# Reordering the front phase: first weight loads and splits, memory key and value projections, and the row norm of x

A Trainium2 kernel in Tile, reviewed for correctness before it was run.

## The reference

~~~python
import jax, jax.numpy as jnp
from jax import lax
import numpy as np
D_MODEL = 1024
BATCH = 1
SEQ = 512
DEPTH = 1
CHUNK = 64
Q_BLOCK = 128
N_MEM = 256
EPS = 1e-6
GLA_HEADS = 4
GLA_DK = D_MODEL // 16
GLA_DV = D_MODEL // 8
GLA_LOWRANK = 16
GLA_TAU = 16.0
FOX_HEADS = 8
FOX_DH = D_MODEL // 16
MEM_HEADS = 4
MEM_DH = D_MODEL // 8
D_FF = 4 * D_MODEL
N_BRANCH = 3
GLA_K = GLA_HEADS * GLA_DK
GLA_V = GLA_HEADS * GLA_DV
FOX_W = FOX_HEADS * FOX_DH
MEM_W = MEM_HEADS * MEM_DH
PROJ_SIZES = (GLA_K, GLA_K, GLA_V, GLA_V, GLA_LOWRANK, FOX_W, FOX_W, FOX_W, FOX_HEADS, MEM_W, N_BRANCH * D_MODEL)
D_IN = 2 * GLA_K + 2 * GLA_V + GLA_LOWRANK + 3 * FOX_W + FOX_HEADS + MEM_W + N_BRANCH * D_MODEL
kernel_name = "hybrid_gla_fox_memory_gated_block"
def rmsnorm(x, g):
    xf = x.astype(jnp.float32)
    r = lax.rsqrt(jnp.mean(xf * xf, axis=-1, keepdims=True) + EPS)
    return (xf * r).astype(x.dtype) * g
def split_cols(t, sizes):
    offs = np.cumsum(np.array(sizes))[:-1].tolist()
    return jnp.split(t, offs, axis=-1)
def gla_chunk_causal(q, k, v, log_a):
    B, S, H, DK = q.shape
    DV = v.shape[-1]
    N = S // CHUNK
    f32 = jnp.float32
    qc = q.reshape(B, N, CHUNK, H, DK).astype(f32)
    kc = k.reshape(B, N, CHUNK, H, DK).astype(f32)
    vc = v.reshape(B, N, CHUNK, H, DV).astype(f32)
    b = jnp.cumsum(log_a.reshape(B, N, CHUNK, H, DK).astype(f32), axis=2)
    b_last = b[:, :, -1:]
    e_pos = jnp.exp(b)
    e_neg = jnp.exp(-b)
    q_pos = qc * e_pos
    a_causal = jnp.einsum('bnthd,bnshd->bnhts', q_pos, kc * e_neg)
    a_anti = jnp.einsum('bnthd,bnshd->bnhts', qc * e_neg, kc * e_pos)
    t_idx = jnp.arange(CHUNK)
    lower = t_idx[:, None] >= t_idx[None, :]
    attn = jnp.where(lower, a_causal, a_anti)
    o_intra = jnp.einsum('bnhts,bnshv->bnthv', attn, vc)
    chunk_kv = jnp.einsum('bnshd,bnshv->bnhdv', kc * jnp.exp(b_last - b), vc)
    chunk_decay = jnp.exp(b_last[:, :, 0])
    def step(state, inp):
        kv, dec = inp
        return state * dec[..., None] + kv, state
    init = jnp.zeros((B, H, DK, DV), f32)
    _, prev = lax.scan(step, init, (jnp.moveaxis(chunk_kv, 1, 0), jnp.moveaxis(chunk_decay, 1, 0)))
    prev = jnp.moveaxis(prev, 0, 1)
    o_inter = jnp.einsum('bnthd,bnhdv->bnthv', q_pos, prev)
    return (o_intra + o_inter).reshape(B, S, H, DV).astype(v.dtype)
def forgetting_attention(q, k, v, log_f):
    B, S, H, Dh = q.shape
    nb = S // Q_BLOCK
    scale = Dh ** -0.5
    F = jnp.cumsum(log_f.astype(jnp.float32), axis=1).transpose(0, 2, 1)
    kh = k.transpose(0, 2, 1, 3)
    vh = v.transpose(0, 2, 1, 3)
    qb = q.reshape(B, nb, Q_BLOCK, H, Dh).transpose(1, 0, 3, 2, 4)
    Fq = F.reshape(B, H, nb, Q_BLOCK).transpose(2, 0, 1, 3)
    k_pos = jnp.arange(S)
    def block(args):
        qi, Fi, i = args
        s = jnp.einsum('bhqd,bhkd->bhqk', qi, kh).astype(jnp.float32) * scale
        s = s + Fi[..., None] - F[:, :, None, :]
        q_pos = i * Q_BLOCK + jnp.arange(Q_BLOCK)
        mask = k_pos[None, :] <= q_pos[:, None]
        p = jax.nn.softmax(jnp.where(mask, s, -jnp.inf), axis=-1)
        return jnp.einsum('bhqk,bhkd->bhqd', p.astype(vh.dtype), vh)
    out = lax.map(block, (qb, Fq, jnp.arange(nb)))
    return out.transpose(1, 0, 3, 2, 4).reshape(B, S, H, Dh)
def memory_attention(q, mk, mv):
    scale = q.shape[-1] ** -0.5
    s = jnp.einsum('bshd,bmhd->bhsm', q, mk).astype(jnp.float32) * scale
    p = jax.nn.softmax(s, axis=-1)
    return jnp.einsum('bhsm,bmhd->bshd', p.astype(mv.dtype), mv)
def setup_inputs(seed: int = 0) -> dict:
    key = jax.random.key(seed)
    ks = jax.random.split(key, 20)
    f32 = jnp.float32
    def nrm(k, shape, fan_in):
        return jax.random.normal(k, shape, f32) * (fan_in ** -0.5)
    def gain(k, shape):
        return 1.0 + 0.02 * jax.random.normal(k, shape, f32)
    L = DEPTH
    return {
        "x": jax.random.normal(ks[0], (BATCH, SEQ, D_MODEL), f32),
        "mem": jax.random.normal(ks[1], (BATCH, N_MEM, D_MODEL), f32),
        "g_mix": gain(ks[2], (L, D_MODEL)),
        "w_in": nrm(ks[3], (L, D_MODEL, D_IN), D_MODEL),
        "w_alpha_up": nrm(ks[4], (L, GLA_LOWRANK, GLA_K), GLA_LOWRANK),
        "b_alpha": 0.02 * jax.random.normal(ks[5], (L, GLA_K), f32),
        "b_forget": jax.random.uniform(ks[6], (L, FOX_HEADS), f32, 1.0, 5.0),
        "g_gla_head": gain(ks[7], (L, GLA_HEADS, GLA_DV)),
        "g_mem": gain(ks[8], (L, D_MODEL)),
        "w_mem_kv": nrm(ks[9], (L, D_MODEL, 2 * MEM_W), D_MODEL),
        "w_gla_o": nrm(ks[10], (L, GLA_V, D_MODEL), GLA_V),
        "w_fox_o": nrm(ks[11], (L, FOX_W, D_MODEL), FOX_W),
        "w_mem_o": nrm(ks[12], (L, MEM_W, D_MODEL), MEM_W),
        "w_out": nrm(ks[13], (L, D_MODEL, D_MODEL), D_MODEL),
        "g_ffn": gain(ks[14], (L, D_MODEL)),
        "w_ff1": nrm(ks[15], (L, D_MODEL, D_FF), D_MODEL),
        "w_ff2": nrm(ks[16], (L, D_FF, D_MODEL), D_FF),
        "g_final": gain(ks[17], (D_MODEL,)),
    }
def reference(x, mem, g_mix, w_in, w_alpha_up, b_alpha, b_forget, g_gla_head, g_mem, w_mem_kv,
              w_gla_o, w_fox_o, w_mem_o, w_out, g_ffn, w_ff1, w_ff2, g_final):
    B, S, D = x.shape
    M = mem.shape[1]
    h = x
    for l in range(DEPTH):
        u = rmsnorm(h, g_mix[l])
        proj = u @ w_in[l]
        (gq, gk, gv, gg, ga, fq, fk, fv, ff, mq, gates) = split_cols(proj, PROJ_SIZES)
        log_a = jax.nn.log_sigmoid(ga @ w_alpha_up[l] + b_alpha[l]) / GLA_TAU
        o_gla = gla_chunk_causal(
            gq.reshape(B, S, GLA_HEADS, GLA_DK) * (GLA_DK ** -0.5),
            gk.reshape(B, S, GLA_HEADS, GLA_DK),
            gv.reshape(B, S, GLA_HEADS, GLA_DV),
            log_a.reshape(B, S, GLA_HEADS, GLA_DK))
        o_gla = rmsnorm(o_gla, g_gla_head[l]) * jax.nn.silu(gg.reshape(B, S, GLA_HEADS, GLA_DV))
        y_gla = o_gla.reshape(B, S, GLA_V) @ w_gla_o[l]
        log_f = jax.nn.log_sigmoid(ff + b_forget[l])
        o_fox = forgetting_attention(
            fq.reshape(B, S, FOX_HEADS, FOX_DH),
            fk.reshape(B, S, FOX_HEADS, FOX_DH),
            fv.reshape(B, S, FOX_HEADS, FOX_DH),
            log_f)
        y_fox = o_fox.reshape(B, S, FOX_W) @ w_fox_o[l]
        mkv = rmsnorm(mem, g_mem[l]) @ w_mem_kv[l]
        mk, mv = jnp.split(mkv, 2, axis=-1)
        o_mem = memory_attention(
            mq.reshape(B, S, MEM_HEADS, MEM_DH),
            mk.reshape(B, M, MEM_HEADS, MEM_DH),
            mv.reshape(B, M, MEM_HEADS, MEM_DH))
        y_mem = o_mem.reshape(B, S, MEM_W) @ w_mem_o[l]
        gt = jax.nn.sigmoid(gates.reshape(B, S, N_BRANCH, D))
        merged = gt[:, :, 0] * y_gla + gt[:, :, 1] * y_fox + gt[:, :, 2] * y_mem
        h = h + merged @ w_out[l]
        u2 = rmsnorm(h, g_ffn[l])
        h = h + jnp.square(jax.nn.relu(u2 @ w_ff1[l])) @ w_ff2[l]
    return rmsnorm(h, g_final)
_drawn_inputs = setup_inputs
def setup_inputs(seed=0):
    import zlib
    import numpy as np
    out = dict(_drawn_inputs(seed))
    spreads = {}
    factors = {'g_mix': 3.76,
     'b_alpha': 8.0,
     'g_gla_head': 23.076,
     'g_mem': 8.0,
     'g_ffn': 11.998,
     'g_final': 8.231}
    for name, (base, spread) in spreads.items():
        noise = np.random.default_rng([zlib.crc32(name.encode()), seed]).standard_normal(out[name].shape)
        drawn = base * np.exp(spread * noise) if base else spread * noise
        out[name] = __import__('jax').numpy.asarray(drawn.astype(out[name].dtype))
    for name, factor in factors.items():
        out[name] = (out[name] * factor).astype(out[name].dtype)
    return out
~~~

## The kernel before

This version passed the check below.

Parts that the change does not touch are left out, as marked.

~~~python
from contextlib import ExitStack, contextmanager
from functools import partial
from itertools import chain, islice
import concourse.bass as bass
import concourse.tile as tile
from concourse import mybir
from concourse._compat import with_exitstack
F32 = mybir.dt.float32
F32R = mybir.dt.float32r
U8 = mybir.dt.uint8
BF16 = mybir.dt.bfloat16
AF = mybir.ActivationFunctionType
ALU = mybir.AluOpType
AX = mybir.AxisListType
P = 128
D = 1024
S = 512
M = 256
KT = D // P
NT = S // P
NF = 32
EPS = 1e-6
NEG = -1e30
LINE = 128
OFF = {"gq": 0, "gk": 256, "gv": 512, "gg": 1024, "ga": 1536, "fq": 1552, "fk": 2064,
       "fv": 2576, "ff": 3088, "mq": 3096, "gate_gla": 3608, "gate_fox": 4632, "gate_mem": 5656}
def chunk_list():
    L = []
    L += [("T", "w_mem_kv", P * j) for j in range(4)]
    L += [("N", "w_mem_kv", 2 * j, 512) for j in range(4)]
    L += [("G",)]
    L += [("T", "w_in", OFF["fq"]), ("T", "w_in", OFF["fk"])]
# ... lines 33 to 52 left out
def hybrid_block(ctx, tc, chunks, wst, xT, memT, xN, cols, gffn, gfin, wup, cst, out):
    nc = tc.nc
    PSUM = bass.MemoryType.PSUM
    index = {c: i for i, c in enumerate(chunks)}
    uid = [0]
    def nm(s):
        uid[0] += 1
        return f"{s}_{uid[0]}"
    cp = ctx.enter_context(tc.tile_pool(name="const", bufs=1))
    wp = ctx.enter_context(tc.tile_pool(name="weights", bufs=3))
    pmm = ctx.enter_context(tc.tile_pool(name="pmm", bufs=4, space=PSUM))
    pa = ctx.enter_context(tc.tile_pool(name="pa", bufs=4, space=PSUM))
    dram = ctx.enter_context(tc.tile_pool(name="dram", bufs=1, space=bass.MemoryType.DRAM))
    def pool(name, side=None, bufs=1):
        return tc.tile_pool(name=name, bufs=bufs, side=side, reuse_waits="tile")
    def mmt(shape=None):
        return pmm.tile(shape or [P, 512], F32, tag="mm", name=nm("mm"))
    def at_(shape=None):
        return pa.tile(shape or [P, 512], F32, tag="a", name=nm("a"))
    def f(ap):
        return ap.bitcast(F32)
    cst_s = cp.tile([P, 6 * P], F32, name="cst_s")
    cols_s = cp.tile([P, 32], F32, name="cols_s")
    msk_s = cp.tile([P, 256], U8, name="msk_s")[:, :64]
    wup_s = cp.tile([P, 264], F32, name="wup_s")
    ident, ones, tri, tri64 = (cst_s[:, i * P:(i + 1) * P] for i in range(4))
    cmask = cst_s[:, 4 * P:5 * P]
    mhalf = cst_s[:, 5 * P + 64:6 * P]
    gmix, gmem, ghead, ones_row = cols_s[:, 0:8], cols_s[:, 8:16], cols_s[:, 16:20], cols_s[:, 20:21]
    def small(pool_, n, tag, name=None, bufs=1):
        return pool_.tile([P, LINE], F32, tag=tag, name=name or nm(tag), bufs=bufs)[:, :n]
    tsum = {(n, q): dram.tile([2 if q else 1, P, 1024], F32, name=f"T{n}_{q}") for q in range(4) for n in (1, 2, 3, 4)}
    def sum_ops():
        for q in range(4):
            for n, src, add in ((1, "11", 0), (3, "12", 0), (1, "12", 1), (3, "22", 1), (2, 1, 0), (2, "22", 1), (4, 2, 0),
                                (4, "21", 1)):
                i = index["F", q, 0 if q else 1, src] if isinstance(src, str) else None
                yield tsum[n, q], tsum[src, q] if i is None else wst[i:i + (2 if q else 1)], add
    sums = sum_ops()
    chunk_n = [0]
    def next_sum(after):
        chunk_n[0] += 1
        op = next(sums, None) if chunk_n[0] > 8 else None
        if op is not None:
            to, src, add_ = op
            if add_:
                d = nc.gpsimd.dma_start(to, src, accum_op=ALU.add, max_dma_last_dim=8192)
            else:
                d = nc.gpsimd.dma_start(to, src)
            tc.add_manual_dep(d.ins, after.name, mybir.DependencyInfo(mybir.DependencyClass.Sync, mybir.DependencyReason.DATA),
                              reason="pace")
    def load_w(key, eng=None):
        i = index[key]
        raw = wp.tile([P, 1024], F32, tag="raw", name=nm("raw"))
        (eng or nc.sync).dma_start(raw, wst[i])
        return raw
    def split_w(raw):
        hi = wp.tile([P, 1024], F32R, tag="hi", name=nm("whi"))
        lo = wp.tile([P, 1024], F32R, tag="lo", name=nm("wlo"))
        cast = nc.scalar.copy(hi, raw)
        nc.vector.tensor_tensor(lo, raw, f(hi), op=ALU.subtract)
        next_sum(cast.ins)
        return hi, lo
    def get_w(key):
        return split_w(load_w(key))
    def mm3(ps, lh, ll, rh, rl, start, stop):
        nc.tensor.matmul(ps, lh, rh, start=start, stop=False)
        nc.tensor.matmul(ps, lh, rl, start=False, stop=False)
        nc.tensor.matmul(ps, ll, rh, start=False, stop=stop)
    def gT(key, rhi, rlo, evac, n=S, mk=mmt):
        hi, lo = (t.rearrange("p (k c) -> p k c", k=KT) for t in (get_w(key) if isinstance(key[0], str) else key))
        ps = mk()
        for k in range(KT):
# ... lines 126 to 128 left out
            yield
    def gN(keys, lhs, nt, mk, evac, tail=1, get=None):
        pss = [mk() if mk else None for _ in range(nt)]
        n = len(keys)
        steps = [[j] for j in range(n - tail)] + [list(range(n - tail, n))]
        for js in steps:
            ws = {j: [t.rearrange("p (k c) -> p k c", k=2) for t in (get or get_w)(keys[j])] for j in js}
            for t in range(nt):
                pss[t] = pss[t] or mmt()
                for j in js:
                    for kk in range(2):
                        k = 2 * j + kk
                        a, b = lhs(k, slice(t * P, (t + 1) * P))
                        mm3(pss[t], a, b, ws[j][0][:, kk, :], ws[j][1][:, kk, :], k == 0, k == 2 * n - 1)
                        if k == 2 * n - 1:
# ... lines 144 to 149 left out
    def weave(steps, *gens):
        fill = chain(*gens)
        for units, *fns in steps:
            for st in fns:
                st()
            run(islice(fill, units))
        run(fill)
    def of(hi, lo):
        return lambda k, sl: (hi[:, k, sl], lo[:, k, sl])
    def split(hi, lo, src):
        nc.scalar.copy(hi, src)
        return nc.vector.tensor_tensor(lo, src, f(hi), op=ALU.subtract).ins
    @contextmanager
    def in_order():
# ... lines 164 to 168 left out
        for i in traced[start:]:
            if i.engine in (nc.scalar.engine, nc.vector.engine, nc.tensor.engine):
                if i.engine in ends:
                    tc.add_manual_dep(i, ends[i.engine].name,
                                      mybir.DependencyInfo(mybir.DependencyClass.NoSync, mybir.DependencyReason.DATA),
                                      reason="in_order")
                ends[i.engine] = i
    def sq_col(pool_, src, n, k, acc, tag):
        if k == 0:
            nc.scalar.activation(acc, src[:, 0, :], AF.Square)
        else:
            sq = pool_.tile([P, n], F32, tag=f"{tag}_sq", name=nm("sq"), bufs=3)
            nc.scalar.activation(sq, src[:, k, :], AF.Square)
            nc.vector.tensor_tensor(acc, acc, sq, op=ALU.add)
    def rms_cols(pool_, acc, n):
        ps = at_()
        for t in range(n // P):
            nc.tensor.matmul(ps[:, t:t + 1], acc[:, t * P:(t + 1) * P], ones[:, 0:1], start=True, stop=True)
        return rsqrt(pool_, ps[:, :n // P], 1.0 / D, n // P)
    def rsqrt(pool_, ss, inv, n):
        ms = pool_.tile([P, n], F32, tag="ms", name=nm("ms"), bufs=2)
        r = pool_.tile([P, n], F32, tag="rr", name=nm("rr"), bufs=2)
        nc.vector.tensor_scalar(ms, ss, inv, EPS, op0=ALU.mult, op1=ALU.add)
        nc.gpsimd.tensor_tensor(r, ms, mhalf[:, :n], op=ALU.pow)
        return r
    def bcast_rows(pool_, r, n, rb, bufs=4):
        ps = at_()
        for t in range(n // P):
            dg = pool_.tile([P, P], F32, tag="dg", name=nm("dg"), bufs=bufs)
            nc.scalar.mul(dg, ident, r[:, t:t + 1])
            nc.tensor.matmul(ps[:, t * P:(t + 1) * P], ones, dg, start=True, stop=True)
        yield
        nc.scalar.copy(rb, ps[:, :n])
    kvst = ExitStack()
    gst = ExitStack()
    ofst = ExitStack()
    up = ctx.enter_context(pool("u"))
    uhi = up.tile([P, KT, S], F32R, tag="uhi", name="uhi")
    ulo = up.tile([P, KT, S], F32R, tag="ulo", name="ulo")
# ... lines 208 to 210 left out
    la = gp.tile([P, NT, 256], F32, name="la")
    gkT = [gp.tile([P, S], F32, name=f"gkT{j}") for j in range(2)]
    gqT = [gp.tile([P, S], F32, name=f"gqT{j}") for j in range(2)]
    both = gp.tile([P, 1024], F32R, tag="gv", name="both")
    sg = [gp.tile([P, S], F32, name=f"sg{j}") for j in range(4)]
    dct = gp.tile([P, 5 * S], F32, name="dct")
    dcs = gp.tile([P, 2 * LINE], F32, name="dcs")
    ofh = [ofp.tile([P, S], F32R, name=f"ofh{j}") for j in range(4)]
    ofl = [ofp.tile([P, S], F32R, name=f"ofl{j}") for j in range(4)]
    mkh = kvp.tile([P, 4, M], F32R, name="mkh")
    mkl = kvp.tile([P, 4, M], F32R, name="mkl")
    mvh = kvp.tile([P, 2, 512], F32R, name="mvh")
    mvl = kvp.tile([P, 2, 512], F32R, name="mvl")
    with pool("front") as fp:
        rxb = sg[3]
        xr = fp.tile([P, KT, S], F32, name="xr")
        FIRST_W = [chunks[j] for j in range(8)] + [("G",), ("T", "w_in", OFF["fq"]), ("T", "w_in", OFF["fk"])]
        raws, ready, loads = {}, {}, {}
        def first_load(i, n=1):
            late = i in (3, 4, 7, 10)
            raws[i] = (fp if late else wp).tile([P, 1024], F32, tag="lead" if late else "raw", name=nm("raw"),
                                                bufs=2 if late else 3)
            for j in range(n):
                sl = slice(j * 1024 // n, (j + 1) * 1024 // n)
                loads[i] = (nc.scalar if n > 1 and j in (1, 2) else nc.sync).dma_start(raws[i][:, sl], wst[index[FIRST_W[i]]][:, sl]).ins
                if n > 1:
                    yield
        def first_high(i, n=1, j=0):
            if i not in ready:
                ready[i] = [wp.tile([P, 1024], F32R, tag=g, name=nm(g)) for g in ("hi", "lo")]
            sl = slice(j * 1024 // n, (j + 1) * 1024 // n)
            cast = nc.scalar.copy(ready[i][0][:, sl], raws[i][:, sl])
            if i > 4:
                next_sum(cast.ins)
        def first_low(i, n=1, j=0):
            sl = slice(j * 1024 // n, (j + 1) * 1024 // n)
            nc.vector.tensor_tensor(ready[i][1][:, sl], raws[i][:, sl], f(ready[i][0][:, sl]), op=ALU.subtract)
        def first_split(i, n=1, j=0):
            first_high(i, n, j)
            first_low(i, n, j)
        def first_w(i):
            run(first_load(i))
            first_split(i)
        get_plain = get_w
        def get_first(key):
            return ready[FIRST_W.index(key)]
        get_w = get_first
        mxh = fp.tile([P, KT, M], F32R, name="mxh")
        mxl = fp.tile([P, KT, M], F32R, name="mxl")
        xacc = dct[:, :S]
        warm = fp.tile([P, 1], F32, name="warm")
        nc.vector.memset(warm, 0.0)
        wz = fp.tile([P, 512], BF16, name="wz")
        nc.gpsimd.memset(wz, 0.0)
        ps = at_()
        for _ in range(11):
            nc.tensor.matmul(ps, wz[:, :P], wz, start=True, stop=True)
        kv = {}
        def mem_in(k):
            return sg[k // 2][:, k % 2 * M:k % 2 * M + M] if k < 6 else dct[:, 4 * S + (k - 6) * M:4 * S + (k - 5) * M]
        def mk_raw(h):
            return gkT[h // 2][:, (h % 2) * M:(h % 2) * M + M]
        def mk_proj(h):
            return gT(("T", "w_mem_kv", P * h), mxh, mxl, lambda ps: kv.update({h: ps}), n=M)
        def mk_take(h):
            nc.scalar.copy(mk_raw(h), kv[h][:, :M])
        def x_squares(*ks):
            for k in ks:
                sq_col(fp, xr, S, k, xacc, "x")
        with in_order():
            nc.scalar.activation(warm, warm, AF.Exp)
            nc.scalar.dma_start(cols_s, cols)
            quarters = first_load(0, 4)
            for j in range(4):
                to = sg[j] if j < 3 else dct[:, 4 * S:5 * S]
                nc.sync.dma_start(to.rearrange("p (k t) -> p k t", k=2), memT[:, 2 * j:2 * j + 2])
                next(quarters)
            def x_load(j):
                nc.sync.dma_start(xr[:, 2 * j:2 * j + 2], xT[:, 2 * j:2 * j + 2])
            run(first_load(1), first_load(2))
            x_load(0)
            run(first_load(3))
            for j in range(1, 4):
                x_load(j)
            nc.sync.dma_start(cst_s[:, :2 * P], cst[:, :2 * P])
            nc.sync.dma_start(cst_s[:, 5 * P:], cst[:, 5 * P:])
            run(first_load(4))
            for k in range(KT):
                m = mem_in(k)
                nc.scalar.mul(mxh[:, k, :], m, gmem[:, k:k + 1])
                nc.vector.scalar_tensor_tensor(mxl[:, k, :], m, gmem[:, k:k + 1], f(mxh[:, k, :]),
                                               op0=ALU.mult, op1=ALU.subtract)
                if k % 2 == 0:
                    first_split(0, 4, k // 2)
            first_split(1, 2, 0)
            first_split(1, 2, 1)
            first_split(2)
            x_squares(0, 1)
            run(mk_proj(0))
            first_split(3)
            x_squares(2, 3)
            run(mk_proj(1))
            x_squares(4, 5, 6, 7)
            run(mk_proj(2))
            mk_take(0)
            mk_take(1)
            first_split(4)
            run(mk_proj(3))
            rx = rms_cols(fp, xacc, S)
            first_w(5)
            mk_take(2)
            mk_take(3)
            mv = gN([("N", "w_mem_kv", 2 * j, 512) for j in range(4)], of(mxh, mxl), 2, mmt,
                    lambda t, ps: kv.update({("v", t): ps}))
            for i in (6, 7):
                run(first_load(i))
            g_raw = load_w(("G",))
            for i in (9, 10):
                run(first_load(i))
            run(islice(mv, 6))
            put = bcast_rows(fp, rx, S, rxb)
            next(put)
            first_high(6)
            first_high(7)
            run(put)
            first_low(6)
            run(islice(mv, 6))
            with tc.issue_after(loads[7]):
                nc.sync.dma_start(cst_s[:, 2 * P:5 * P], cst[:, 2 * P:5 * P])
                nc.sync.dma_start(wup_s, wup)
            ends = {}
            def x_high(k):
                nc.vector.scalar_tensor_tensor(xr[:, k, :], xr[:, k, :], gmix[:, k:k + 1], rxb, op0=ALU.mult, op1=ALU.mult)
                ends[0] = nc.scalar.copy(uhi[:, k, :], xr[:, k, :]).ins
            def x_low(k):
                ends[1] = nc.vector.tensor_tensor(ulo[:, k, :], xr[:, k, :], f(uhi[:, k, :]), op=ALU.subtract).ins
            x_high(0)
            x_high(1)
            first_low(7)
            run(mv)
            x_low(0)
            raw3, w3 = (t.rearrange("p (k c) -> p k c", k=KT) for t in (g_raw, both))
            nc.scalar.copy(both, g_raw)
            low = slice(64, P)
            nc.vector.tensor_tensor(w3[:, :, low], raw3[:, :, low], f(w3[:, :, low]), op=ALU.subtract)
            first_high(9)
            x_high(2)
            x_low(1)
            first_low(9)
            x_high(3)
            x_low(2)
            first_split(10)
            for k in range(4, KT):
                x_high(k)
                x_low(k - 1)
            x_low(KT - 1)
            for t in range(2):
                nc.scalar.copy(gqT[t], kv["v", t])
        u_ends = ends[0], ends[1]
        get_w = get_plain
    def proj(c, evac, mk=mmt):
        return gT(("T", "w_in", c), uhi, ulo, evac, mk=mk)
    def gla_g(pool_, j):
        def evac(ps):
            tt = pool_.tile([P, S], F32, tag="tt", name=nm("tt"))
# ... lines 376 to 379 left out
    def v_chunks(c, evac):
        return gN([("N", "w_in", 2 * j, c) for j in range(4)], of(uhi, ulo), NT, mmt, evac)
    with pool("fox") as xp:
        gaT = dct[:, 1056:1056 + S]
# ... lines 384 to 391 left out
        lf = xp.tile([P, NT, 8], F32, name="lf")
        ab = dct[:, :1056].rearrange("p (t c) -> p t c", t=NT)
        Fc = xp.tile([P, NT, 8], F32, name="Fc")
        off = xp.tile([P, NT, 8], F32, name="off")
        abf = ab.rearrange("p t c -> p (t c)")
        nF = abf[:32, :P]
        dF = dram.tile([8, 8, P], F32, name="dF")
        SLOTS = ((0, 6), (1, 3), (2, 4), (5, None))
        def decay_logs():
# ... lines 401 to 406 left out
            nc.scalar.activation(ab, ab, AF.Exp, scale=-1.0)
            ln = nc.scalar.activation(ab, ab, AF.Ln, bias=1.0).ins
            nc.vector.tensor_tensor(lf, lf, ab[:, :, 256:], op=ALU.subtract)
            return ln, nc.vector.tensor_tensor(la, la, ab[:, :, :256], op=ALU.subtract).ins
        def decay_sums():
            ps = at_()
# ... lines 413 to 432 left out
        V = xp.tile([P, NT, 8, 64], F32, name="V")
        PT = [xp.tile([P, 1280], F32, name=f"PT{e}") for e in range(2)]
        Pts = [[xp.tile([P, P * (i + 1)], F32, name=f"P{e}{i}") for i in range(NT)] for e in range(2)]
        QK = {}
        half = [slice(64 * e, 64 * e + 64) for e in range(2)]
        def fox_pair(j):
            Q, K = QK[j] = [[xp.tile([P, S], F32R, tag=f"{a}{b}", name=nm(a), bufs=2) for b in "hl"] for a in "QK"]
# ... lines 440 to 451 left out
        def fox_rows(j):
            live["F", j] = []
            for e in range(2):
                h = 2 * j + e
                F = xp.tile([P, 8, P], F32, tag="nFb", name=nm("nFb"), bufs=4)
                nc.scalar.dma_start(F[:, :7, :], dF[h:h + 1, :7, :].to_broadcast([P, 7, P]))
                diag = F[:, 2:8, :].rearrange("p (a b) c -> p a b c", a=2)[:, :, 0:2, :]
                m = cmask.rearrange("p (a b c) -> p a b c", a=1, b=1).to_broadcast([P, 2, 2, P])
                nc.gpsimd.tensor_tensor(diag, diag, m, op=ALU.add)
                live["F", j].append(F)
            live["s", j] = [[xp.tile([P, NT], F32, tag=f"{n}{e}", name=nm(n), bufs=2) for n in ("mx", "rs", "ri")]
                            for e in range(2)]
        def fox_scores(j):
# ... lines 465 to 467 left out
            for i in range(2):
                fox_soft(j, i, [b[:, i, :] for b in low])
            for i, mk in ((2, at_), (3, mmt)):
                pss = [mk() for _ in range(2)]
                fox_part(j, i, pss)
                fox_soft(j, i, pss)
        def fox_part(j, i, pss):
            (qh, ql), (kh, kl) = QK[j]
            w = max(P * (i + 1), 256)
            sl = slice(i * P, (i + 1) * P)
            for a, (q, k) in enumerate(((qh, kh), (qh, kl), (ql, kh))):
                for e in range(2):
# ... lines 480 to 500 left out
        def fox_turns():
            last = at_([P, 2, 256])
            for e in range(2):
                Ps, pt, mk = Pts[e], PT[e], mmt if e else at_
                b0, b1 = mk(), mk()
                for i in range(NT):
# ... lines 507 to 525 left out
        def gla_q(j):
            return proj(OFF["gq"] + P * j, lambda ps: nc.scalar.mul(gqT[j], ps, 0.125))
        def gla_k(j):
            return proj(OFF["gk"] + P * j, lambda ps: nc.scalar.copy(gkT[j], ps))
        def mem_split():
            own = xp.tile([P, 4, M], F32, tag="nFb", name="memsum", bufs=4)
            acc, rmb = own[:, 0, :], own[:, 3, :]
            for k in range(KT):
                if k == 0:
                    nc.scalar.activation(acc, mem_in(0), AF.Square)
                else:
                    sq = own[:, 1 + k % 2, :]
                    nc.scalar.activation(sq, mem_in(k), AF.Square)
                    nc.vector.tensor_tensor(acc, acc, sq, op=ALU.add)
            yield
            rm = rms_cols(xp, acc, M)
            yield
            run(bcast_rows(xp, rm, M, rmb, 2))
# ... lines 544 to 553 left out
        with tc.issue_after(u_ends[0]), tc.issue_after(u_ends[1]):
            run(*lead)
            fv = v_chunks(OFF["fv"], v_evac)
            run(islice(fv, 4))
            z_end = decay_logs()
            run(islice(fv, 10))
            nc.vector.tensor_copy(msk_s, cst_s[:, 5 * P:5 * P + 64])
        decay_sums()
        mem = mem_split()
        with tc.issue_after(z_end[0]), tc.issue_after(z_end[1]):
            next(mem)
        run(islice(fv, 4))
        decay_rows()
        next(mem)
        run(fv)
        pair = fox_pair(1)
        run(islice(pair, 6))
        run(mem)
        run(pair)
# ... lines 573 to 584 left out
    keep.tile([P, 112], F32, name="edge_pad")
    Y = keep.tile([P, NT, D], F32, name="Y")
    mst = ExitStack()
    omp = mst.enter_context(pool("omem", side="right"))
    om = omp.tile([P, KT, S], F32R, tag="om", name="om")
    def y_out(wo, lhs, to):
        for c in range(2):
            yield from gN([("N", wo, 2 * j, 512 * c) for j in range(2)], lhs, NT, mmt,
                          lambda t, ps, c=c: nc.scalar.copy(to[:, t, 512 * c:512 * c + 512], ps))
    gs = {}
    NC = 8
# ... lines 596 to 613 left out
    with pool("mematt") as ap:
        sc = float(P) ** -0.5
        st = {}
        def mem_q(h):
            def evac(ps):
                st["q", h] = [ap.tile([P, S], F32R, tag=g, name=nm(g), bufs=2) for g in ("qh", "ql")]
                split(*st["q", h], ps)
            return proj(OFF["mq"] + P * h, evac, at_)
        def mem_scores(h):
            qh, ql = st["q", h]
            mx = ap.tile([P, NT], F32, tag="mx", name=nm("mx"), bufs=2)
            rs = ap.tile([P, NT], F32, tag="rs", name=nm("rs"), bufs=2)
            ri = ap.tile([P, NT], F32, tag="ri", name=nm("ri"), bufs=2)
            if h == 0:
                ap.tile([P, LINE - 48], F32, name="stat_pad")
            Pm = st["p", h] = ap.tile([P, NT, M], F32, tag="Pm", name=nm("Pm"), bufs=2)
            for g in range(2):
                ps = at_([P, 2, M])
                for i in range(2):
                    sl = slice((2 * g + i) * P, (2 * g + i + 1) * P)
                    mm3(ps[:, i, :], qh[:, sl], ql[:, sl], mkh[:, h, :], mkl[:, h, :], True, True)
                m2 = mx[:, 2 * g:2 * g + 2]
# ... lines 636 to 644 left out
        def mem_turn(h):
            Pm = st["p", h]
            ph, pl = st["t", h] = [ap.tile([P, 2, S], F32R, tag=g, name=nm(g), bufs=1) for g in ("ph", "pl")]
# ... lines 648 to 652 left out
        def mem_values(h):
            ph, pl = st["t", h]
            po = at_()
            for m in range(2):
                sl = slice(h * P, (h + 1) * P)
                mm3(po, mvh[:, m, sl], mvl[:, m, sl], ph[:, m, :], pl[:, m, :], m == 0, m == 1)
            split(om[:, h, :], om[:, 4 + h, :], po)
        run(mem_q(0))
        steps = []
        for h in range(6):
            for units, fn, i in ((3, mem_values, h - 2), (2 if h < 4 else 6, mem_turn, h - 1),
                                 (0, lambda i: run(mem_q(i)), h + 1), (5 if h else 8, mem_scores, h)):
                if 0 <= i < 4:
                    steps.append((units, partial(fn, i), *([partial(decays, (dct, dcs), 0)] if fn is mem_turn and i == 1 else [])))
        fox_o = [(ofh[k], ofl[k]) for k in range(4)]
        y_fox = y_out("w_fox_o", lambda k, sl: tuple(x[:, sl] for x in fox_o[k]), Y)
        gv = gp.tile([P, NT, 512], F32, tag="gv", name="gv")
        gvg = v_chunks(OFF["gv"], lambda t, ps: nc.scalar.copy(gv[:, t, :], ps))
        weave(steps, y_fox, islice(gvg, 16))
    kvst.close()
    ofst.close()
    ogp = mst.enter_context(pool("ogla", side="right"))
    og = ogp.tile([P, KT, S], F32R, name="og")
    ymp = mst.enter_context(pool("ymem", side="right"))
    YM = ymp.tile([P, NT, D], F32, tag="ym", name="YM")
    with pool("gla") as lp:
        half = [slice(64 * e, 64 * e + 64) for e in range(2)]
        dct1 = lp.tile([P, 5 * S], F32, name="dct1")
        dcs1 = lp.tile([P, 2 * LINE], F32, name="dcs1")
# ... lines 682 to 684 left out
        def key_turn(j):
# ... lines 686 to 689 left out
            gs["k", j] = lp.tile([P, NT, P], F32, name=f"kdT{j}")
            nc.scalar.copy(gs["k", j], pk)
        def states(j):
            dec, kdT = gs["d", j][0], gs["k", j]
            prev = gs["s", j] = lp.tile([P, NC, P], F32, name=f"prev{j}")
# ... lines 695 to 705 left out
        def gla_scores(j):
            at = gs["a", j] = lp.tile([P, 2, NT, 64], F32, name=f"at{j}")
            ps = [at_([P, 2, NT, 64]) for _ in range(2)]
            for m, (kk, qq) in enumerate(gs["d", j][2]):
                for t in range(NT):
                    for o in range(2):
                        sl = slice(t * P + 64 * o, t * P + 64 * o + 64)
                        for e in range(2):
                            nc.tensor.matmul(ps[e][half[o], m, t, :], kk[half[e], sl], qq[half[e], sl], start=True, stop=True)
# ... lines 715 to 718 left out
        def gla_intra(j):
# ... lines 720 to 727 left out
            for po in pos:
                nc.scalar.copy(lp.tile([P, NT, 1], F32, tag="seen", name=nm("seen"), bufs=2), po[:, :, 0:1])
        def gla_values(j):
# ... lines 731 to 735 left out
            for e in range(2):
                h, po = 2 * j + e, pos[e]
                sq = part(e, 2).rearrange("p (t c) -> p t c", t=NT)
                ss = lp.tile([P, NT], F32, tag="ss", name=nm("ss"), bufs=2)
                nc.scalar.activation(sq, po, AF.Square)
                nc.vector.tensor_reduce(ss, sq, axis=AX.X, op=ALU.add)
                r = rsqrt(lp, ss, 1.0 / P, NT)
                on = gs["o", h] = part(j, 3 + e).rearrange("p (t c) -> p t c", t=NT)
                for t in range(NT):
# ... lines 745 to 760 left out
        steps = [(9, partial(decays, (dct1, dcs1), 1), partial(key_turn, 0), partial(gla_scores, 0)),
                 (9, partial(key_turn, 1), partial(gla_scores, 1)), call(6, states, 0, 1), call(4, gla_intra, 0, 1),
                 call(14, gla_values, 0, 1), call(6, gla_turn, *range(4))]
        weave(steps, gvg, y_out("w_mem_o", lambda k, sl: (om[:, k, sl], om[:, 4 + k, sl]), YM))
    gst.close()
    lent = mst.enter_context(pool("lent", side="right"))
    def lend(tag, shape=(P, 1024), dt=F32R):
        return lent.tile(list(shape), dt, tag=tag, name=nm(tag), bufs={"D": 3, "L": 1}[tag])
# ... lines 769 to 772 left out
    with pool("gates") as tp:
        sh, sl_ = (tp.tile([P, 3, 4, 256], F32R, name=n) for n in ("sh", "sl"))
        B11, B12 = ([tp.tile([P, 1024], F32, name=f"g{n}{i}") for i in range(2)] for n in ("11", "12"))
        X, G = ([tp.tile([P, S], F32, name=f"{n}{t}") for t in range(2)] for n in "XG")
        GATES = ("gate_fox", "gate_mem", "gate_gla")
        YG = omp.tile([P, NT, D], F32, tag="om", name="YG")
        ys = (Y, YM, YG)
        held, marks = {}, {}
        def block(g, b, i):
            kh, ch = (int(x) - 1 for x in b)
            return wst[index["N", "w_in", 4 * kh + 2 * i, OFF[GATES[g]] + 512 * ch]]
        def fresh(g, b, to):
            for i in range(2):
                nc.sync.dma_start(to[i], block(g, b, i))
        def own(x, i, j):
            return x[:, 4 * j:4 * j + 4, 256 * i:256 * i + 256]
# ... lines 789 to 791 left out
        def u_sum(n):
            def low(x, y):
                to = full("L")
                nc.gpsimd.tensor_tensor(to, f(own(ulo, *x)), f(own(ulo, *y)), op=ALU.subtract)
                return to
            def op(to, x, y, o):
# ... lines 798 to 814 left out
        SLOT = {7: 0, 6: 1, 3: 2}
        U = {1: (0, 0), 2: (0, 1), 5: (1, 0), 4: (1, 1)}
        def lhs_of(n):
            return [own(x, *U[n]) if n in U else y[:, SLOT[n]] for x, y in ((uhi, sh), (ulo, sl_))]
        def halves(raw):
            hi, lo = (wp.tile([P, 1024], F32R, tag=g, name=nm(g)) for g in ("hi", "lo"))
            split(hi, lo, raw)
            return [x.rearrange("p (k c) -> p k c", k=2) for x in (hi, lo)]
        def factor(g, n, i):
            if n in (2, 3):
                raw = wp.tile([P, 1024], F32, tag="raw", name=nm("raw"))
                marks["load", g, n, i] = nc.sync.dma_start(raw, block(g, {2: "21", 3: "22"}[n], i)).ins
                return halves(raw)
            to, x = {1: (B11, None), 7: (B12, "22"), 5: (B11, "12"), 6: (B12, "11"), 4: (B12, "21")}[n]
            if x is not None:
                nc.gpsimd.dma_start(to[i], block(g, x, i), accum_op=ALU.add)
            return halves(to[i])
        def gating(g, t, c, th, src=None):
            marks["tanh", g, t, c] = nc.scalar.activation(th, th if src is None else src, AF.Tanh, scale=0.5).ins
            y, to = (x[:, t, 512 * c:512 * c + 512] for x in (ys[g], Y))
            if g == 0:
# ... lines 836 to 839 left out
        def gate_evac(g, n, t, ps):
# ... lines 841 to 845 left out
            th = tp.tile([P, S], F32, tag="th", name=nm("th"), bufs=3)
# ... lines 847 to 859 left out
        def gate(g):
            for n in (1, 2, 7, 5, 6, 3, 4):
                if n in (2, 4):
                    ps = held[{2: 1, 4: 7}[n]]
                else:
                    ps = held[n] = [(at_ if n in (7, 5) else mmt)() for _ in range(2)]
                lh, ll = lhs_of(n)
                for i in range(2):
                    wh, wl = factor(g, n, i)
                    if i == 1 and g < 2 and n in (5, 4):
                        fresh(g + 1, *{5: ("11", B11), 4: ("12", B12)}[n])
                    for t in range(2):
                        for kk in range(2):
                            k = 2 * i + kk
                            st = slice(t * P, t * P + P)
                            a, b = lh[:, k, st], ll[:, k, st]
                            go = k == 0 and n not in (2, 4)
                            w = dict(skip_group_check=True)
                            nc.tensor.matmul(ps[t], a, wh[:, kk, :], start=go, stop=False, **w)
# ... lines 879 to 893 left out
        weave([(8,), (8, partial(u_sum, 7)), (8, partial(u_sum, 5)), (6, partial(u_sum, 6)), (2, partial(u_sum, 3))],
              y_out("w_gla_o", lambda k, sl: (og[:, k, sl], og[:, 4 + k, sl]), YG))
        run(first, gate(1))
        ml = ymp.tile([P, KT, S], F32R, tag="ym", name="ml")
        last = gate(2)
        run(islice(last, 43))
        turn(0, 0)
        run(islice(last, 2))
        turn(1, 0)
        run(last)
# ... lines 904 to 906 left out
    hN = [hp.tile([P, D], F32, name=f"h{t}") for t in range(NT)]
    hss = small(hp, 2 * NT, "hss").rearrange("p (t c) -> p t c", c=2)
    gf = hp.tile([P, D], F32, tag="gf", name="gf")
    nc.sync.dma_start(gf, gffn)
    def sumsq(sq, src, t, c, n):
        nc.scalar.activation(sq, src[:, 512 * c:512 * c + 512], AF.Square, scale=D ** -0.5, accum_out=hss[:, t, n:n + 1])
    def rms_tile(pool_, t):
        ms = pool_.tile([P, 1], F32, tag="ms", name=nm("ms"), bufs=2)
        r = pool_.tile([P, 1], F32, tag="rr", name=nm("rr"), bufs=2)
        nc.vector.tensor_scalar(ms, hss[:, t, 1:2], hss[:, t, 0:1], EPS, op0=ALU.add, op1=ALU.add)
        nc.gpsimd.tensor_tensor(r, ms, mhalf[:, :1], op=ALU.pow)
        return r
    u2 = [up.tile([P, 4, 4, 256], F32R, tag=g, name=n) for g, n in (("uhi", "u2h"), ("ulo", "u2l"))]
    with pool("outp") as op_:
        mh = og
        for t in range(NT):
            nc.sync.dma_start(hN[t], xN[t * P:(t + 1) * P, :])
        b11, b12 = ([Y[:, 2 * n + i, :] for i in range(2)] for n in range(2))
        plain = {(0, 0): b11[0], (0, 1): b11[1], (1, 0): b12[0], (1, 1): b12[1]}
        def res_evac(c):
            def go(t, ps):
                cs = slice(512 * c, 512 * c + 512)
                nc.vector.tensor_tensor(hN[t][:, cs], hN[t][:, cs], ps, op=ALU.add)
                sumsq(op_.tile([P, 512], F32, tag="hsq", name=nm("hsq"), bufs=2), hN[t], t, c, c)
                if c == 1:
                    r = rms_tile(op_, t)
                    un[t] = op_.tile([P, D], F32, tag="un", name=nm("un"), bufs=2)
# ... lines 934 to 938 left out
        TURNS = {3: (2, 1), 5: (3, 1), 11: (0, 1), 13: (1, 1), 19: (2, 0), 21: (3, 0)}
        def own_w(key):
            hi, lo = (op_.tile([P, 1024], F32R, tag=g, name=nm(g), bufs=2) for g in ("fhi", "flo"))
# ... lines 942 to 995 left out
    FIRST = (1, 2, 5, 6, 3, 7, 4)
    SECOND = (1, 2, 5, 3, 6, 7, 4)
    mst.close()
    with pool("ff") as yp:
        ev, od = ([yp.tile([P, 2, 512], F32, name=f"{n}{i}") for i in range(2)] for n in ("ev", "od"))
        s1 = [yp.tile([P, 512], F32, name=f"s1{i}") for i in range(2)]
        ch, cl = ([yp.tile([P, 4, 512], F32R, name=f"{n}{i}") for i in range(2)] for n in ("ch", "cl"))
        R6, R7 = ([yp.tile([P, 512], F32, name=f"R{n}{t}") for t in range(2)] for n in (6, 7))
        u2s = [yp.tile([P, 3, 4, 256], F32R, name=n) for n in ("u2sh", "u2sl")]
        NQ = 4
        held.clear()
        assert next(sums, None) is None
        def scratch():
            return yp.tile([P, S], F32, tag="sq", name=nm("sq"), bufs=2)
# ... lines 1010 to 1013 left out
        def split_b(raw):
            hi, lo = (wp.tile([P, 1024], F32R, tag=g, name=nm(g)) for g in ("hi", "lo"))
# ... lines 1016 to 1018 left out
        def ring(src):
            load_n[0] += 1
            raw = (yp if load_n[0] % 4 == 0 else wp).tile([P, 1024], F32, tag="raw", name=nm("raw"))
# ... lines 1022 to 1110 left out
        def evac(q, n, t, ps):
# ... lines 1112 to 1124 left out
            if n in (6, 7) and not last:
                R = (R6 if n == 6 else R7)[t]
# ... lines 1127 to 1134 left out
        LEFT = {1: 0, 2: 1, 5: 2, 6: 3, 3: 0, 7: 1, 4: 2}
# ... lines 1136 to 1172 left out
        def last_blocks():
# ... lines 1174 to 1191 left out
            def times(to, x, c):
                nc.vector.tensor_tensor(to, x, g_[c], op=ALU.mult)
            def give(t, c, x, eng=nc.sync):
                eng.dma_start(out[t * P:(t + 1) * P, 512 * c:512 * c + 512], x)
            with in_order():
# ... lines 1197 to 1218 left out
                for t in range(2):
                    E, G = R6[t], s1[t]
# ... lines 1221 to 1252 left out
                fin = [yp.tile([P, S], F32, name=nm("fin")) for _ in range(2)]
# ... lines 1254 to 1280 left out
        for q in range(1, NQ):
            first_product(q, 0)
            load_blocks(q)
            if q == NQ - 1:
                gl = hp.tile([P, D], F32, tag="gf", name="gl")
# ... lines 1286 to 1292 left out
def layout(inputs):
    import numpy as np
    W = {n: np.asarray(inputs[n])[0] for n in ("w_in", "w_mem_kv", "w_gla_o", "w_fox_o", "w_mem_o", "w_out", "w_ff1", "w_ff2")}
# ... lines 1296 to 1353 left out
def build(chunks, arrays):
    import concourse.bacc as bacc
    nc = bacc.Bacc("TRN2", target_bir_lowering=False, num_devices=1)
    args = [nc.dram_tensor(f"in_{n}_dram", a.shape, mybir.dt.from_np(a.dtype), kind="ExternalInput").ap()
            for n, a in arrays.items()]
    out = nc.dram_tensor("out_0_dram", (S, D), F32, kind="ExternalOutput").ap()
# ... lines 1360 to 1370 left out
~~~

## The change

The change keeps the tensor engine busier while the first weights and `x` arrive. One more quarter of the first chunk goes out on the scalar queue, chunk 4 is loaded and split sooner, and one warm-up matmul is added. The memory value projection `mv` now starts before the norm of `x` and is advanced in smaller pieces around the splits of chunks 5 and 6. The gpsimd power of the norm is cut into four column pieces so that the diagonal tiles of `bcast_rows` can start early.

~~~diff
--- before.py
+++ after.py
@@ -179,18 +179,20 @@
         else:
             sq = pool_.tile([P, n], F32, tag=f"{tag}_sq", name=nm("sq"), bufs=3)
             nc.scalar.activation(sq, src[:, k, :], AF.Square)
             nc.vector.tensor_tensor(acc, acc, sq, op=ALU.add)
-    def rms_cols(pool_, acc, n):
+    def rms_cols(pool_, acc, n, parts=1):
         ps = at_()
         for t in range(n // P):
             nc.tensor.matmul(ps[:, t:t + 1], acc[:, t * P:(t + 1) * P], ones[:, 0:1], start=True, stop=True)
-        return rsqrt(pool_, ps[:, :n // P], 1.0 / D, n // P)
-    def rsqrt(pool_, ss, inv, n):
+        return rsqrt(pool_, ps[:, :n // P], 1.0 / D, n // P, parts)
+    def rsqrt(pool_, ss, inv, n, parts=1):
         ms = pool_.tile([P, n], F32, tag="ms", name=nm("ms"), bufs=2)
         r = pool_.tile([P, n], F32, tag="rr", name=nm("rr"), bufs=2)
         nc.vector.tensor_scalar(ms, ss, inv, EPS, op0=ALU.mult, op1=ALU.add)
-        nc.gpsimd.tensor_tensor(r, ms, mhalf[:, :n], op=ALU.pow)
+        for j in range(parts):
+            sl = slice(j * n // parts, (j + 1) * n // parts)
+            nc.gpsimd.tensor_tensor(r[:, sl], ms[:, sl], mhalf[:, sl], op=ALU.pow)
         return r
     def bcast_rows(pool_, r, n, rb, bufs=4):
         ps = at_()
         for t in range(n // P):
@@ -231,9 +233,9 @@
             raws[i] = (fp if late else wp).tile([P, 1024], F32, tag="lead" if late else "raw", name=nm("raw"),
                                                 bufs=2 if late else 3)
             for j in range(n):
                 sl = slice(j * 1024 // n, (j + 1) * 1024 // n)
-                loads[i] = (nc.scalar if n > 1 and j in (1, 2) else nc.sync).dma_start(raws[i][:, sl], wst[index[FIRST_W[i]]][:, sl]).ins
+                loads[i] = (nc.scalar if n > 1 and j < 3 else nc.sync).dma_start(raws[i][:, sl], wst[index[FIRST_W[i]]][:, sl]).ins
                 if n > 1:
                     yield
         def first_high(i, n=1, j=0):
             if i not in ready:
@@ -262,9 +264,9 @@
         nc.vector.memset(warm, 0.0)
         wz = fp.tile([P, 512], BF16, name="wz")
         nc.gpsimd.memset(wz, 0.0)
         ps = at_()
-        for _ in range(11):
+        for _ in range(12):
             nc.tensor.matmul(ps, wz[:, :P], wz, start=True, stop=True)
         kv = {}
         def mem_in(k):
             return sg[k // 2][:, k % 2 * M:k % 2 * M + M] if k < 6 else dct[:, 4 * S + (k - 6) * M:4 * S + (k - 5) * M]
@@ -289,13 +291,14 @@
                 nc.sync.dma_start(xr[:, 2 * j:2 * j + 2], xT[:, 2 * j:2 * j + 2])
             run(first_load(1), first_load(2))
             x_load(0)
             run(first_load(3))
-            for j in range(1, 4):
-                x_load(j)
+            x_load(1)
+            x_load(2)
+            run(first_load(4))
+            x_load(3)
             nc.sync.dma_start(cst_s[:, :2 * P], cst[:, :2 * P])
             nc.sync.dma_start(cst_s[:, 5 * P:], cst[:, 5 * P:])
-            run(first_load(4))
             for k in range(KT):
                 m = mem_in(k)
                 nc.scalar.mul(mxh[:, k, :], m, gmem[:, k:k + 1])
                 nc.vector.scalar_tensor_tensor(mxl[:, k, :], m, gmem[:, k:k + 1], f(mxh[:, k, :]),
@@ -309,32 +312,34 @@
             run(mk_proj(0))
             first_split(3)
             x_squares(2, 3)
             run(mk_proj(1))
-            x_squares(4, 5, 6, 7)
+            x_squares(4, 5)
+            first_split(4)
+            x_squares(6, 7)
             run(mk_proj(2))
             mk_take(0)
             mk_take(1)
-            first_split(4)
             run(mk_proj(3))
-            rx = rms_cols(fp, xacc, S)
-            first_w(5)
+            run(first_load(5))
+            mv = gN([("N", "w_mem_kv", 2 * j, 512) for j in range(4)], of(mxh, mxl), 2, mmt,
+                    lambda t, ps: kv.update({("v", t): ps}))
+            run(islice(mv, 3))
+            first_split(5)
+            rx = rms_cols(fp, xacc, S, 4)
             mk_take(2)
             mk_take(3)
-            mv = gN([("N", "w_mem_kv", 2 * j, 512) for j in range(4)], of(mxh, mxl), 2, mmt,
-                    lambda t, ps: kv.update({("v", t): ps}))
             for i in (6, 7):
                 run(first_load(i))
             g_raw = load_w(("G",))
             for i in (9, 10):
                 run(first_load(i))
-            run(islice(mv, 6))
+            run(islice(mv, 5))
+            first_split(6)
             put = bcast_rows(fp, rx, S, rxb)
             next(put)
-            first_high(6)
             first_high(7)
             run(put)
-            first_low(6)
             run(islice(mv, 6))
             with tc.issue_after(loads[7]):
                 nc.sync.dma_start(cst_s[:, 2 * P:5 * P], cst[:, 2 * P:5 * P])
                 nc.sync.dma_start(wup_s, wup)
~~~

## The check

The check is the build for the chip, then a run in the instruction-level simulator with its race detector on. The run must end, and the outputs must be finite and agree with the reference within bounds. The ways it can end:

A. it passes
B. a data race: two accesses to the same memory (SBUF, PSUM or DRAM) that nothing orders, a PSUM bank conflict among them
C. a semaphore race: a wait that different increments can meet, or an increment or clear that is not ordered with a wait and can change what the wait sees
D. deadlock or hang: instructions wait on each other for ever, whether the build finds the cycle, the simulator stops, or the run times out
E. NaN or inf turns up in an output or on the way
F. wrong values: finite, but they differ from the reference by more than the check allows
G. a read of memory that was never written or still holds another tile's data, or an access out of bounds
H. the build refuses the kernel: no space, an operand or instruction that the hardware rules do not allow, or a check of the builder such as low-precision accumulation
I. the chip stops the program with an error

## The review, before the run

**Generator positions of `mv` (highest risk).** `mv` is `gN` over four keys with `nt` = 2 and `tail=1`. Its weights are fetched once per step by `get_first`, from `ready[4]` to `ready[7]`. The line holding the `yield` is not shown, so the granularity has to be inferred.
- The `w_gla_o` weave allots 8+8+8+6+2 = 32 units to `y_out`. That equals 2 column halves × 2 keys × 4 row tiles × 2 `kk`.
- The weave in `gla` allots 48 units, which equals the 16 left in `gvg` plus 32.
- So there is one yield per `mm3`, and each step of `mv` is 2 × 2 = 4 yields.

Before the change, `mv` was advanced by 6 and 6, which is 12. That is exactly steps 0 to 2, and step 3 ran in `run(mv)`, directly after `first_low(7)`.

After the change, `mv` is advanced by 3, 5 and then the untouched `run(islice(mv, 6))`, which is 14.
- Yields 1–3 are step 0 and use `ready[4]`, which is split before `mk_proj(2)`. Safe.
- Yields 4–8 finish steps 0 and 1 and use `ready[5]`, split by `first_split(5)`. Safe.
- Yields 9–12 are step 2 and use `ready[6]`, split by `first_split(6)`. Safe.
- Yields 13 and 14 are step 3, row tile 0, `kk` 0 and 1. They use `ready[7]`.

By then only `first_high(7)` has run. It creates both tiles, so `get_first` raises no KeyError, but it writes only `ready[7][0]`. The low half is written by `first_low(7)`, which still stands after `x_high(1)`. The second matmul of `mm3`, `nc.tensor.matmul(ps, lh, rl, ...)`, therefore reads `ws[3][1]` before any instruction has written it.

No dependency can repair this. In trace order the read comes first, so the later subtraction becomes a write after a read. `in_order()` also holds the tensor stream in that order.

The `lo` tag has three slots, used by chunks 0,1,2,3,4,5,6,7 as 0,1,2,0,1,2,0,1. The tile of chunk 7 takes the slot that held the low half of chunk 4, whose bytes are still there. The simulator refuses such a read. This is the place that deserves the least trust.

**hi/lo slot reuse.** Chunk 3 reuses chunk 0 after `mk_proj(0)`. Chunk 4 reuses chunk 1 after `mk_proj(1)`. Chunk 5 reuses chunk 2 after `mk_proj(2)`. Chunk 6 reuses chunk 3 after `mk_proj(3)`. The high half of chunk 7 reuses chunk 4 after step 0. No split is traced ahead of the matmuls that free its slot, so there is no cycle here.

**Raw slots.** The `raw` order is 0, 1, 2, 5, 6, G, 9, and each reuse follows the split of the earlier chunk. The two `lead` slots hold chunks 3 and 4, then 7 and 10. Loading chunk 4 sooner takes the free second slot.

**PSUM.** The four `mk_proj` tiles fill the four `pmm` slots. The two tiles of `mv` need the slots of heads 0 and 1, and `mk_take(0)` and `mk_take(1)` are traced before `mv` starts. Delaying `mk_take(2)` and `mk_take(3)` blocks nothing. The `pa` slots for warm-up, norm and broadcast stay within four.

**Norm pieces.** With `n` = 4 and `parts` = 4, the slices are columns 0, 1, 2 and 3, which cover `r` completely. Other callers keep `parts=1` and the full slice. `mhalf` is loaded by the same DMA, only later in the queue.

**x sums.** `x_squares` still covers 0 to 7 before `rms_cols`.

**DMA quarters.** Four `next(quarters)` calls still issue four disjoint slices. The queue change alters timing only.

**Pacing counter.** `first_high` with `i > 4` still calls `next_sum` five times, so the later `assert next(sums, None) is None` sees the same count.

**Warm-up.** The twelfth matmul has the same operands and start/stop flags as the other eleven.

Chances: A 5%, B 2%, C 1%, D 6%, E 3%, F 4%, G 76%, H 3%, I 0%.

Forecast: G

## The result

The version read memory that it had not written, or went out of bounds.

~~~text
RuntimeError: Attempt to read data for sbuf tensor lo_49_419 (id: 80) accessed memory that's potentially conflicting with
  - lo_23_284 (line 242, id: 60)
~~~

## The repair

A later version passed the same check. Against the failing version:

~~~diff
--- before.py
+++ after.py
@@ -333,19 +333,19 @@
             g_raw = load_w(("G",))
             for i in (9, 10):
                 run(first_load(i))
             run(islice(mv, 5))
             first_split(6)
             put = bcast_rows(fp, rx, S, rxb)
             next(put)
             first_high(7)
             run(put)
-            run(islice(mv, 6))
+            run(islice(mv, 4))
             with tc.issue_after(loads[7]):
                 nc.sync.dma_start(cst_s[:, 2 * P:5 * P], cst[:, 2 * P:5 * P])
                 nc.sync.dma_start(wup_s, wup)
             ends = {}
             def x_high(k):
                 nc.vector.scalar_tensor_tensor(xr[:, k, :], xr[:, k, :], gmix[:, k:k + 1], rxb, op0=ALU.mult, op1=ALU.mult)
                 ends[0] = nc.scalar.copy(uhi[:, k, :], xr[:, k, :]).ins
             def x_low(k):
                 ends[1] = nc.vector.tensor_tensor(ulo[:, k, :], xr[:, k, :], f(uhi[:, k, :]), op=ALU.subtract).ins
~~~

## Why

**The fault.** The line that breaks is one the change left alone: the `run(islice(mv, 6))` that follows `run(put)`. What changed is how far `mv` has already advanced when control reaches it.

`mv` is a `gN` generator over four weight chunks with `nt` = 2 and `tail=1`, so it has four steps, one per chunk. Each step issues 2 row tiles × 2 `kk` = 4 `mm3` calls. The `yield` lies in lines left out, but the `weave` budgets fit one yield per `mm3`, which makes 16 in all.

- Before the change: 6 + 6 = 12 yields, exactly steps 0 to 2. Step 3 ran in `run(mv)`, right after `first_low(7)`.
- After the change: 3 + 5 + 6 = 14 yields. Yields 13 and 14 are step 3, row tile 0, both `kk`.

Step 3 fetches `ready[7]`. At that point only `first_high(7)` has run. That function allocates both tiles, in `ready[i] = [wp.tile([P, 1024], F32R, tag=g, name=nm(g)) for g in ("hi", "lo")]`, but writes only index 0. The lookup therefore succeeds. The second matmul of `mm3`, `nc.tensor.matmul(ps, lh, rl, start=False, stop=False)`, then reads a low half that nothing has written. Its writer, `first_low(7)`, comes later in code order, after `x_high(1)`.

**The message.** The names can be checked by counting `nm` calls in the printed code in the order in which they run, taking the left-out lines to add none.
- The warm-up tile is 1. The raws of chunks 0 to 4 are 2 to 6.
- The count reaches `hi` and `lo` of chunk 4 as 22 and 23, so `lo_23` is the low half of chunk 4.
- It goes on to 48 and 49 at `first_high(7)`, so `lo_49` is the low half of chunk 7.

Both numbers match the message. The tag `lo` has three slots. Chunks 0 to 7 take them as 0, 1, 2, 0, 1, 2, 0, 1, so chunk 7 lands where chunk 4 was. With no write to `lo_49` yet, the bytes still belong to `lo_23`, and the simulator refuses the read.

**The repair.** One line changes: 6 becomes 4, so 3 + 5 + 4 = 12. The generator again stops after step 2. It fetches chunk 7 only when `run(mv)` resumes it, after `first_low(7)`. That puts the write before the read in the code, so a true dependency orders them. It cures the fault rather than hiding it.

The repaired version keeps everything else in the change and passes. The extra quarter on the scalar queue, the twelfth warm-up matmul, the earlier load and split of chunk 4, the earlier start of `mv`, the column pieces of `rsqrt` and `first_split(6)` therefore do not cause the failure by themselves. What counts is that slices of 3 and 5 replace the earlier 6 while the last slice stays at 6.

**Not settled.** The message does not say which of yields 13 and 14 raised the error; yield 13 is the first to read the tile. Moving `first_low(7)` ahead of the slice of six should also give a valid order, but that is not run.

## On a chip

It would probably do harm there, though this was not run on a chip. By the code, the second matmul of each `mm3` of step 3 on row tile 0 would multiply by the leftover low half of chunk 4 instead of that of chunk 7, because the later write in `first_low(7)` can only be ordered after that read. The memory values of row tile 0, the first 128 memory rows, would then be wrong in their low-order correction term, probably finite and with no error raised.

## The review in hindsight

The review named the fault, the tile, the earlier owner of the slot and the letter. The deciding step was adding up the generator: "After the change, `mv` is advanced by 3, 5 and then the untouched `run(islice(mv, 6))`, which is 14." It then set the two surplus yields against what had been written by that point, and saw that `first_high(7)` allocates both halves but fills only one.

The yield granularity had to be inferred because the line was left out. The review drew it from two `weave` budgets, and the earlier total of 12, which falls exactly on a step boundary, agrees with it. The slot sequence for `lo` predicted chunk 4 as the earlier owner, and the `nm` count to `lo_23` agrees. No real flaw shows.

## What to carry to other kernels

When a generator is advanced in fixed slices, a change to the size of one slice shifts what the later slices execute until another change makes up for it, including lines the diff does not touch. Add up the slices again and set each total against the producers that must have run by then. A lookup that succeeds proves only that a tile was allocated: where one function allocates a pair and fills half of it, check the writer of each half separately. Tile orders conflicting accesses to a tile in the order in which the code makes them, so it does not move a later write ahead of an earlier read of the same bytes.
